# A change to a kernel

A Trainium2 kernel in Tile. Each change is traced through the code before it is run; then its result is given, and at the end why.

## The reference

~~~python
import numpy as np
def setup_inputs():
    batch, heads, seq, dim = 8, 12, 512, 64
    depth = int(np.log2(seq))
    return {
        "Q": np.random.randn(batch, heads, seq, dim).astype(np.float32),
        "K": np.random.randn(batch, heads, seq, dim).astype(np.float32),
        "V": np.random.randn(batch, heads, seq, dim).astype(np.float32),
    }
def reference(Q: np.ndarray, K: np.ndarray, V: np.ndarray) -> np.ndarray:
    batch, heads, seq, dim = Q.shape
    scale = 1.0 / np.sqrt(dim)
    mask = np.zeros((seq, seq))
    for i in range(seq):
        mask[i, i] = 1
        parent = i
        while parent > 0:
            parent = (parent - 1) // 2
            mask[i, parent] = 1
    scores = np.einsum('bhqd,bhkd->bhqk', Q, K) * scale
    scores = scores + (1 - mask) * (-1e9)
    weights = np.exp(scores - np.max(scores, axis=-1, keepdims=True))
    weights = weights / (np.sum(weights, axis=-1, keepdims=True) + 1e-10)
    return np.einsum('bhqk,bhkd->bhqd', weights, V).astype(np.float32)
import numpy as _np_drawn
_drawn = setup_inputs
def setup_inputs():
    _np_drawn.random.seed(105976188)
    return _drawn()
~~~

## The kernel

This version passes the check below.

~~~python
from contextlib import ExitStack
import numpy as np
import ml_dtypes
import concourse.bass as bass
import concourse.tile as tile
from concourse import bass_utils, mybir
from concourse._compat import with_exitstack
CODE = 2048.0
CODE_ROWS = 40
NOUT = 22
BEHIND = 56
UNITS = (
    ("A", 0), ("B", 0), ("L", 3), ("L", 1), ("A", 3), ("B", 3),
    ("T", 0), ("T", 3), ("T", 2), ("T", 1),
    ("A", 2), ("B", 2), ("L", 0), ("L", 2), ("A", 1), ("B", 1),
)
ROWS = {"T": 0, "L": 32, "A": 64, "B": 96}
WUNITS = (
    ("A", 3), ("B", 3), ("L", 1), ("L", 3), ("A", 0), ("B", 0),
    ("T", 1), ("T", 3), ("T", 0), ("T", 2),
    ("A", 2), ("B", 2), ("L", 0), ("L", 2), ("A", 1), ("B", 1),
)
MIXED = {1: 0, 3: 1, 0: 2, 2: 3}
LEAVES = {3: 0, 0: 1, 2: 2, 1: 3}
TOP = 6
TILE2 = (0, 12, 10, 2)
WTILE2 = (2, 12, 10, 0)
SELF = (2, 3, 2, 3)
ORDER = (2, 0, 3, 1)
PLACE = (1, 3, 0, 2)
VTILE = ((0, 0), (1, 0), (2, 0), (1, 1), (2, 1))
WVTILE = ((0, 0), (1, 0), (1, 1), (2, 0), (2, 1))
def _psum_unit(u):
    return 9 * (u % 2) + u // 2
def _slot_layout(t):
    found = sorted((_psum_unit(u), ROWS[kind]) for u, (kind, s) in enumerate(UNITS) if s == t)
    return [r for _, r in found], [u for u, _ in found]
def _rows(kind, parity):
    if parity and kind in "AB":
        return 64 + "AB".index(kind) + 2 * np.arange(32)
    return ROWS[kind] + np.arange(32)
def _nodes(u0, units=UNITS, parity=False):
    return np.concatenate([4 * _rows(kind, parity) + t for kind, t in units[u0:u0 + 4]])
def _path(n):
    return [1.0 if c == "1" else -1.0 for c in bin(n + 1)[3:]]
def _mask_codes():
    k1 = np.zeros((64, 128), np.float32)
    q1 = np.zeros((64, 4, 128), np.float32)
    k2 = np.zeros((64, 128), np.float32)
    q2 = np.zeros((64, 4, 128), np.float32)
    k1w = np.zeros((64, 128), np.float32)
    k2w = np.zeros((64, 128), np.float32)
    def key(codes, row, bits, col, node):
        path = _path(node)
        assert len(path) <= bits
        codes[row:row + len(path), col] = np.array(path) * CODE
        codes[row + bits, col] = -len(path) * CODE
    def query(codes, row, bits, col, node):
        path = _path(node)[:bits]
        codes[(slice(row, row + len(path)),) + col] = path
        codes[(row + bits,) + col] = 1.0
    for c, node in enumerate(_nodes(TOP)):
        key(k1, 0, 7, c, node)
    for c, node in enumerate(_nodes(TOP, WUNITS)):
        key(k1w, 0, 7, c, node)
    for t in range(4):
        for c, node in enumerate(_nodes(TILE2[t])):
            key(k2, 10 * t, 9, c, node)
        for c, node in enumerate(_nodes(WTILE2[t], WUNITS, True)):
            key(k2w, 10 * t, 9, c, node)
        for p in range(128):
            node = 4 * p + t
            query(q1, 0, 7, (PLACE[t], p), node)
            if p >= 32:
                query(q2, 10 * (SELF[t] if p < 64 else t), 9, (PLACE[t], p), node)
    return np.concatenate([k1, q1.reshape(64, -1), k2, q2.reshape(64, -1), k1w, k2w], axis=1)
EYE = ((0, 1, 2), (2, 3, 2), (6, -2, -1), (0, 3, 2), (1, 2, 1))
def _eye_twice():
    return np.concatenate([np.eye(128, dtype=np.float32)] * 2, axis=1)
@with_exitstack
def kernel_body(
    ctx: ExitStack,
    tc: tile.TileContext,
    Q: bass.AP,
    K: bass.AP,
    V: bass.AP,
    out: bass.AP,
):
    nc = tc.nc
    B, H, S, D = Q.shape
    P = nc.NUM_PARTITIONS
    assert S == 512 and D == 64 and P == 128 and (B * H) % 4 == 0
    scale = float(1.0 / np.sqrt(D))
    NH = B * H
    NQ = NH // 4
    NP = 2 * NQ
    WIDE = 8
    KB, VB = 8, 16
    assert NH % VB == 0
    fp32 = mybir.dt.float32
    bf16 = mybir.dt.bfloat16
    int32 = mybir.dt.int32
    AF = mybir.ActivationFunctionType
    ALU = mybir.AluOpType
    Qr = Q.rearrange("b h (p t) d -> p (b h) (t d)", t=4)
    Kr = K.rearrange("b h (p t) d -> p (b h) (t d)", t=4)
    Qw, Kw = [
        x.rearrange("b (h2 hp) (r s) d -> (hp r) (b h2) (s d)", hp=2, s=8) for x in (Q, K)
    ]
    Vr = V.rearrange("b h (p t) d -> p (b h) (t d)", t=4)
    Or = out.rearrange("b h (p t) d -> p (b h) (t d)", t=4)
    perm_dram = nc.inline_tensor(_eye_twice().astype(ml_dtypes.bfloat16), name="tree_eye")
    code_dram = nc.inline_tensor(
        _mask_codes()[0:CODE_ROWS].astype(ml_dtypes.bfloat16), name="tree_codes"
    )
    ctx.enter_context(tc.manual_schedule())
    consts = ctx.enter_context(tc.tile_pool(name="consts", bufs=1))
    loads = ctx.enter_context(tc.tile_pool(name="loads", bufs=4))
    vloads = ctx.enter_context(tc.tile_pool(name="vloads", bufs=3))
    work = ctx.enter_context(tc.tile_pool(name="work", bufs=4))
    etpool = ctx.enter_context(tc.tile_pool(name="etpool", bufs=3))
    small = ctx.enter_context(tc.tile_pool(name="small", bufs=4))
    opool = ctx.enter_context(tc.tile_pool(name="opool", bufs=NOUT))
    psS = ctx.enter_context(tc.tile_pool(name="psS", bufs=1, space=bass.MemoryType.PSUM))
    psT = ctx.enter_context(tc.tile_pool(name="psT", bufs=1, space=bass.MemoryType.PSUM))
    psO = ctx.enter_context(tc.tile_pool(name="psO", bufs=1, space=bass.MemoryType.PSUM))
    ptile = consts.tile([P, 256], bf16)
    codes = consts.tile([P, 1536], bf16)
    first = {}
    for name, src in (("K", Kr), ("Q", Qr)):
        first[name] = consts.tile([P, 2, 4, D], fp32, name=f"first{name}")
    def first_load(eng, name, src):
        eng.dma_start(
            out=first[name][:, :, :, :].rearrange("p h t d -> p h (t d)"), in_=src[:, 0:2, :]
        )
    first_load(nc.sync, "K", Kr)
    nc.scalar.dma_start(out=ptile[:, :], in_=perm_dram.ap())
    first_load(nc.scalar, "Q", Qr)
    nc.sync.dma_start(out=codes[0:CODE_ROWS, :], in_=code_dram.ap())
    eye = ptile[:, 0:256]
    def eye_blocks(first, x, y):
        return bass.AP(
            eye.tensor, eye.offset + 32 * first,
            [list(eye.ap[0]), [32 * x, 2], [32 * y, 2], [1, 32]],
        )
    qperm, *perms = [eye_blocks(*e) for e in EYE]
    k1code = codes[:, 0:128]
    q1code = codes[:, 128:640]
    k2code = codes[:, 640:768]
    q2code = codes[:, 768:1280]
    k1wide = codes[:, 1280:1408]
    k2wide = codes[:, 1408:1536]
    idle = consts.tile([P, 512], bf16)
    nc.vector.memset(idle[:, :], 0.0)
    warm = small.tile([P, 1], fp32, name="warm")
    nc.vector.memset(warm[:, :], 0.0)
    nc.scalar.activation(out=warm[:, :], in_=warm[:, :], func=AF.Exp, scale=scale)
    nc.scalar.copy(out=codes[64:64 + CODE_ROWS, 0:1280], in_=codes[0:CODE_ROWS, 0:1280])
    NV = 2
    NE = 3
    vts, e2s = [], []
    for n in range(NE):
        e2_n = consts.tile([P, 2, 4, 128], bf16, name=f"e2_{n}")
        nc.vector.memset(e2_n[:, :, :, 0:32], 0.0)
        e2s.append(e2_n)
    for n in range(NV):
        vt_n = [
            consts.tile([P, VB, k, D + 2], bf16, name=f"vt{n}_{part}")
            for part, k in enumerate((1, 2, 2))
        ]
        for vt_part in vt_n:
            nc.vector.memset(vt_part[:, :, :, D:D + 1], 1.0)
        vts.append(vt_n)
    qsts, ksts, vsts = {}, {}, {}
    issued = {(name, h) for name in ("kst", "qst") for h in (0, 1)}
    qTs, kTs, kqs, obs, ets, ofs = {}, {}, {}, {}, {}, {}
    ktp = psT.tile([P, 32, 32], bf16, name="ktp")
    qtp = psT.tile([P, 32, 32], bf16, name="qtp")
    def load(kept, pool, name, size, src, h0, n):
        b = h0 // size
        issued.update((name, h) for h in range(h0, h0 + n))
        if b not in kept:
            kept[b] = pool.tile([P, size, 4, D], bf16, name=name)
        return nc.gpsimd.dma_start(
            out=kept[b][:, h0 % size:h0 % size + n, :, :].rearrange("p h t d -> p h (t d)"),
            in_=src[:, h0:h0 + n, :],
        )
    def load_qk(kept, name, narrow, wide, h0, n):
        if h0 < 2 * WIDE:
            return load(kept, loads, name, KB, narrow, h0, n)
        b = h0 // KB
        issued.update((name, h) for h in range(h0, h0 + n))
        if b not in kept:
            kept[b] = loads.tile([P, KB, 4, D], bf16, name=name)
        return nc.gpsimd.dma_start(
            out=kept[b][:, h0 % KB:h0 % KB + n, :, :].rearrange(
                "p (g x) t d -> p g (x t d)", x=2
            ),
            in_=wide[:, h0 // 2:(h0 + n) // 2, :],
        )
    def load_k(h0, n):
        return load_qk(ksts, "kst", Kr, Kw, h0, n)
    def load_q(h0, n):
        return load_qk(qsts, "qst", Qr, Qw, h0, n)
    def head(i, a):
        return 2 * i + a if i < WIDE else 4 * (i // 2) + i % 2 + 2 * a
    def load_v(h0, n):
        assert h0 + n <= VB
        issued.update((part, h) for part in ("upper", "even", "odd") for h in range(h0, h0 + n))
        return load(vsts, vloads, "vst", VB, Vr, h0, n)
    def load_rows(o, *names):
        if o not in vsts:
            vsts[o] = vloads.tile([P, VB, 4, D], bf16, name="vst")
        for name in names:
            p0, n, row, step = {"even": (0, 32, 64, 2), "odd": (32, 32, 65, 2), "upper": (64, 64, 0, 1)}[name]
            issued.update((name, h) for h in range(VB * o, VB * o + VB))
            nc.gpsimd.dma_start(
                out=vsts[o][p0:p0 + n, :, :, :].rearrange("p h t d -> p h (t d)"),
                in_=Vr[row:row + step * (n - 1) + 1:step, VB * o:VB * o + VB, :],
            )
    def needs(part, o, h0, h1, *names):
        assert all((name, VB * o + h) in issued for name in names for h in range(h0, h1)), (part, o)
        issued.update(("vt", part, VB * o + h) for h in range(h0, h1))
    def stepped(src, step):
        return bass.AP(
            src.tensor, src.offset, [list(src.ap[0]), list(src.ap[1]), [step * D, 2], [1, D]]
        )
    def spread(copy, o, part, h0, h1):
        vt, vst = vts[o % NV], vsts[o]
        if o:
            h = slice(h0, h1)
            if part in range(6, 10):
                needs(part, o, h0, h1, "upper")
                j = part - 6
                src = vst[64:96, h, WUNITS[TOP + j][1], :]
                dst = vt[0][32 * j:32 * j + 32, h, 0, 0:D]
            elif part == "M":
                needs(part, o, h0, h1, "upper", "even", "odd")
                src, dst = vst[:, h, 2:4, :], vt[2][:, h, :, 0:D]
            elif part == "X":
                assert all(("vt", "M", VB * o + k) in issued for k in range(h0, h1))
                needs(part, o, h0, h1, "upper")
                src, dst = vst[96:128, h, 0:2, :], vt[2][64:96, h, :, 0:D]
            elif part == "Y":
                needs(part, o, h0, h1, "even", "odd")
                src, dst = vst[0:64, h, 0:2, :], vt[1][64:128, h, :, 0:D]
            else:
                needs(part, o, h0, h1, "upper")
                q, slot = {"Z0": (0, 1), "Z1": (32, 3)}[part]
                src = stepped(vst[96:128, h, slot, :], -1)
                dst = vt[1][q:q + 32, h, :, 0:D]
        elif part < 4:
            needs(part, o, h0, h1, "upper")
            pair, slot, step = ((2, 0, 3), (2, 2, -1), (1, 3, -3), (1, 1, 1))[part]
            src = stepped(vst[32:64, h0:h1, slot, :], step)
            dst = vt[pair][32 * part:32 * part + 32, h0:h1, :, 0:D]
        elif part < 6:
            needs(part, o, h0, h1, "even", "odd")
            r = part - 4
            src = vst[64:128, h0:h1, r:3 + r:2, :]
            dst = vt[1 + r][64 * r:64 * r + 64, h0:h1, :, 0:D]
        else:
            needs(part, o, h0, h1, "upper")
            j = part - 6
            src = vst[0:32, h0:h1, UNITS[TOP + j][1], :]
            dst = vt[0][32 * j:32 * j + 32, h0:h1, 0, 0:D]
        if copy != nc.vector.tensor_copy:
            dst, src = dst.bitcast(int32), src.bitcast(int32)
        return copy(out=dst, in_=src)
    PARTS = ((0, 1, 2, 3, 4, 5, 6, 7, 8, 9), ("M", "X", "Y", "Z0", "Z1", 6, 7, 8, 9))
    def spread_top(o, h0=0, h1=VB):
        for part in range(6, 10):
            spread(nc.gpsimd.tensor_copy, o, part, h0, h1)
    def spread_pool(*pieces):
        for piece in pieces:
            spread(nc.gpsimd.tensor_copy, *piece)
    q1wide, q2wide = [q.rearrange("p (c u) -> p u c", u=2) for q in (q1code, q2code)]
    def transpose_one(dst, i, a, t, units, st, perm):
        step = units[1] - units[0]
        if units[2] - units[1] == step:
            dst = dst[64 * a:64 * a + 64, units[0]:units[3] + 1:step, :]
        else:
            gap = units[2] - units[0]
            dst = dst[64 * a:64 * a + 64, units[0]:units[0] + 2 * gap, :].rearrange(
                "p (x y) c -> p x y c", x=2
            )[:, :, 0:2, :]
        h = head(i, a)
        nc.tensor.transpose(out=dst, in_=st[h // KB][:, h % KB, t, :], identity=perm)
    def narrow_copy(i, k, src):
        src = bass.AP(src.tensor, src.offset, [list(src.ap[0]), [32, 8], [9 * 32, 2], [1, 32]])
        nc.vector.tensor_copy(
            out=kqs[i][:, k, 0:16, :].rearrange("p (x y) c -> p x y c", y=2), in_=src
        )
    def narrow_k(i):
        for t in range(4):
            for a in range(2):
                transpose_one(ktp, i, a, t, _slot_layout(t)[1], ksts, perms[t])
        kqs[i] = kq = work.tile([P, 2, 20, 32], bf16, name="kq")
        kTs[i] = kq[:, 0, 0:16, :]
        qTs[i] = kq[:, 1, 0:16, :].rearrange("p (t u) c -> p t (u c)", t=4)
        narrow_copy(i, 0, ktp)
    def narrow_q(i):
        for x, t in enumerate(ORDER):
            for a in range(2):
                transpose_one(
                    qtp, i, a, t, [2 * x, 2 * x + 1, 2 * x + 9, 2 * x + 10], qsts, qperm,
                )
        narrow_copy(i, 1, qtp)
    def columns(src, first, *dims):
        src = src[:, first:first + 1]
        return bass.AP(src.tensor, src.offset, [list(src.ap[0])] + [list(d) for d in dims])
    def slots(st, i):
        return st[2 * i // KB].rearrange("p (g x) t d -> p g (x t) d", x=2)
    def wide_k(i):
        kp = ktp.rearrange("p u c -> p (u c)")
        st = slots(ksts, i)
        for u in range(2):
            for t in range(4):
                mixed = 64 * MIXED[t] + 32 * u
                leaves = 512 + 64 * LEAVES[t] + 32 * u
                for a in range(2):
                    nc.tensor.transpose(
                        out=columns(
                            kp[64 * a:64 * a + 64, :], mixed, (256, 2), (leaves - mixed, 2), (1, 32)
                        ),
                        in_=st[:, 2 * i % KB // 2 + a, 4 * u + t, :],
                        identity=ptile[:, 0:128],
                    )
        kk = work.tile([P, 2, 20, 32], bf16, name="kq")
        flat = kk.rearrange("p b u c -> p (b u c)")
        for b in range(2):
            kTs[i + b] = kk[:, b, :, :]
        nc.vector.tensor_copy(
            out=columns(flat, 32 * TOP, (640, 2), (32, 4), (2, 16), (1, 2)),
            in_=columns(kp, 0, (256, 2), (64, 4), (1, 16), (32, 2)),
        )
        nc.vector.tensor_copy(
            out=columns(flat, 64, (320, 4), (32, 2), (2, 16), (1, 2)),
            in_=columns(kp, 16, (128, 4), (64, 2), (1, 16), (32, 2)),
        )
        nc.vector.tensor_copy(
            out=columns(flat, 0, (320, 4), (128, 2), (1, 64)),
            in_=columns(kp, 512, (128, 4), (64, 2), (1, 64)),
        )
    def wide_q(i):
        qp = qtp.rearrange("p u c -> p (u c)")
        halves = qp.rearrange("p (b c) -> p b c", b=2)
        st = slots(qsts, i)
        for u in range(2):
            for x, t in enumerate(ORDER):
                c = 256 * u + 64 * x
                for a in range(2):
                    nc.tensor.transpose(
                        out=halves[64 * a:64 * a + 64, :, c:c + 64],
                        in_=st[:, 2 * i % KB // 2 + a, 4 * u + t, :],
                        identity=ptile[:, 0:128],
                    )
        qq = work.tile([P, 2, 20, 32], bf16, name="kq")
        for b in range(2):
            qTs[i + b] = qq[:, b, 0:16, :].rearrange("p (t u) c -> p t (u c)", t=4)
        nc.vector.tensor_copy(
            out=qq[:, :, 0:16, :].rearrange("p b u c -> p b (u c)"), in_=halves
        )
    def turn(name, i):
        heads = [head(i + b, a) for b in range(2 if i >= WIDE else 1) for a in range(2)]
        assert all((name, h) in issued for h in heads), (name, i)
        {"kst": (narrow_k, wide_k), "qst": (narrow_q, wide_q)}[name][i >= WIDE](i)
        return i + (2 if i >= WIDE else 1)
    def keys(i, a, u):
        return kTs[i][64 * a:64 * a + 64, u:u + 4, :].rearrange("p u c -> p (u c)")
    def scores1(i):
        sp = psS.tile([P, 2, 512], fp32, name="s1")
        for a in range(2):
            nc.tensor.matmul(
                out=sp[:, a, :],
                lhsT=(k1code if i < WIDE else k1wide)[64 * a:64 * a + CODE_ROWS, :],
                rhs=(q1code[64 * a:64 * a + CODE_ROWS, :] if i < WIDE
                     else q1wide[64 * a:64 * a + CODE_ROWS, :, :]),
                start=True, stop=False,
            )
        for a in range(2):
            nc.tensor.matmul(
                out=sp[:, a, :], lhsT=keys(i, a, TOP),
                rhs=qTs[i][64 * a:64 * a + 64, :, :].rearrange("p t c -> p (t c)"),
                start=False, stop=True,
            )
        et = etpool.tile([P, 2, 4, 128], bf16, name="e1")
        nc.scalar.activation(
            out=et[:, :, :, :].rearrange("p a t c -> p (a t c)"),
            in_=sp[:, :, :].rearrange("p a c -> p (a c)"),
            func=AF.Exp, scale=scale,
        ) if i < WIDE else nc.scalar.activation(
            out=et[:, :, :, :].rearrange("p a t (r u) -> p a (t r) u", u=2),
            in_=sp[:, :, :].rearrange("p a (u c) -> p a c u", u=2),
            func=AF.Exp, scale=scale,
        )
        ets[i] = et
    def scores2_wide(i):
        sp = psS.tile([P, 2, 4, 128], fp32, name="s2")
        flat = sp[:, :, :, :].rearrange("p a t c -> p a (t c)").rearrange(
            "p a (u c) -> p a u c", u=2
        )
        qT = qTs[i].rearrange("p t c -> p (t c)").rearrange("p (u c) -> p u c", u=2)
        for a in range(2):
            nc.tensor.matmul(
                out=flat[:, a, :, :].rearrange("p u (t c) -> p u t c", t=4)[:, :, :, 16:64],
                lhsT=k2wide[64 * a:64 * a + CODE_ROWS, :],
                rhs=q2wide[64 * a:64 * a + CODE_ROWS, :, :].rearrange(
                    "p u (t c) -> p u t c", t=4
                )[:, :, :, 16:64],
                start=True, stop=False,
            )
        for t, lo, hi in ((2, 16, 96), (0, 96, 128), (3, 144, 224), (1, 224, 256)):
            for a in range(2):
                nc.tensor.matmul(
                    out=flat[:, a, :, lo:hi], lhsT=keys(i, a, WTILE2[t]),
                    rhs=qT[64 * a:64 * a + 64, :, lo:hi], start=False, stop=t == 1,
                    skip_group_check=t in (2, 3),
                )
        for a in range(2):
            nc.scalar.activation(
                out=e2s[i % NE][:, a, :, 32:128].rearrange("p t (r u) -> p t r u", u=2),
                in_=flat[:, a, :, :].rearrange("p u (t r) -> p t r u", t=4)[:, :, 16:64, :],
                func=AF.Exp, scale=scale,
            )
    def scores2(i):
        if i >= WIDE:
            return scores2_wide(i)
        sp = psS.tile([P, 2, 4, 128], fp32, name="s2")
        flat = sp[:, :, :, :].rearrange("p a t c -> p a (t c)")
        for a in range(2):
            nc.tensor.matmul(
                out=sp[:, a, :, 32:128], lhsT=k2code[64 * a:64 * a + CODE_ROWS, :],
                rhs=q2code[64 * a:64 * a + CODE_ROWS, :].rearrange(
                    "p (t c) -> p t c", t=4
                )[:, :, 32:128],
                start=True, stop=False,
            )
        for t, lo, hi in ((2, 32, 192), (0, 192, 256), (3, 288, 448), (1, 448, 512)):
            for a in range(2):
                nc.tensor.matmul(
                    out=flat[:, a, lo:hi], lhsT=keys(i, a, TILE2[t]),
                    rhs=qTs[i][64 * a:64 * a + 64, :, :].rearrange("p t c -> p (t c)")[:, lo:hi],
                    start=False, stop=t == 1, skip_group_check=t in (2, 3),
                )
        nc.scalar.activation(
            out=e2s[i % NE][:, :, :, 32:128].rearrange("p a t c -> p (a t) c"),
            in_=sp[:, :, :, 32:128].rearrange("p a t c -> p (a t) c"),
            func=AF.Exp, scale=scale,
        )
    def values(i):
        if i < NP - 1:
            obs[i] = ob = psO.tile([P, 2, 512], fp32, name="ob")
        else:
            obs[i] = ob = psS.tile([P, 2, 512], fp32, name="s1")
        e1, e2, vt = ets[i], e2s[i % NE], vts[(head(i, 0) // VB) % NV]
        vtile = VTILE if i < WIDE else WVTILE
        assert all(("vt", n, head(i, a)) in issued for n in PARTS[i >= WIDE] for a in range(2))
        def product(e, a, t, tile_v, lo=0, hi=128, **flags):
            nc.tensor.matmul(
                out=ob[lo:hi, a, 65 * t:65 * t + 65],
                lhsT=e[:, a, PLACE[t], lo:hi],
                rhs=vt[vtile[tile_v][0]][:, head(i, a) % VB, vtile[tile_v][1], 0:D + 1],
                **flags,
            )
        def halves(a):
            for t in (0, 1):
                product(e2, a, t, 1 + SELF[t], 0, 64, start=False, stop=t == 1)
                product(e2, a, t, 1 + t, 64, 128, start=False, stop=t == 1)
        for a in range(2):
            for t in range(4):
                product(e1, a, t, 0, start=t == 0, stop=False)
            for t in (2, 3):
                product(e2, a, t, 1 + t, start=False, stop=False)
            if i == NP - 1:
                halves(a)
        if i < NP - 1:
            for a in range(2):
                halves(a)
    def norm(i):
        q, r = divmod(i, 2)
        if r == 0:
            ofs[q] = opool.tile([P, 4, 4, D], fp32, name="of")
        o4 = obs[i][:, :, 0:260].rearrange("p a (t c) -> p a t c", c=D + 1)
        rec = small.tile([P, 2, 4, 1], fp32, name="rec")
        for a, n in ((0, 2),) if i < NP - 1 else ((0, 1), (1, 1)):
            nc.vector.reciprocal(out=rec[:, a:a + n, :, :], in_=o4[:, a:a + n, :, D:D + 1])
            nc.vector.tensor_tensor(
                out=ofs[q][:, head(i, a) % 4:head(i, a + n - 1) % 4 + 1:head(i, 1) - head(i, 0), :, :],
                in0=o4[:, a:a + n, :, 0:D],
                in1=rec[:, a:a + n, :, :].to_broadcast([P, n, 4, D]),
                op=ALU.mult,
            )
    def store(eng, q, h0=0, n=4, step=1):
        return eng.dma_start(
            out=Or[:, 4 * q + h0:4 * q + h0 + step * (n - 1) + 1:step, :],
            in_=ofs[q][:, h0:h0 + step * (n - 1) + 1:step, :, :].rearrange(
                "p h t d -> p h (t d)"
            ),
        )
    APART, APART_AT, APART_ROWS, FEW_ROWS = 19, 41, 60, 12
    def store_rows(eng, q, h0, *bounds):
        for p0, p1 in zip(bounds, bounds[1:]):
            eng.dma_start(
                out=Or[p0:p1, 4 * q + h0:4 * q + h0 + 2, :],
                in_=ofs[q][p0:p1, h0:h0 + 2, :, :].rearrange("p h t d -> p h (t d)"),
            )
    def store_apart():
        store_rows(nc.sync, APART, 0, 0, APART_ROWS, P)
    def pool_program():
        ops = [
            (load_k, 2, 2), (load_q, 2, 2), (load_v, 0, 4), (load_v, 4, 4),
            (load_k, 4, 2), (load_k, 6, 2), (load_q, 4, 2), (load_k, 8, 4),
            (load_q, 6, 2), (load_q, 8, 4), (load_v, 8, 8), (load_k, 12, 4),
            (load_q, 12, 4), (load_k, 16, 4), (load_rows, 1, "upper"),
            (load_q, 16, 4), (load_rows, 1, "even"), (load_k, 20, 4), (load_rows, 1, "odd"),
            (load_q, 20, 4), (load_k, 24, 8), (load_q, 24, 4), (load_rows, 2, "upper"),
            (load_q, 28, 4), (load_k, 32, 4), (load_rows, 2, "even", "odd"),
            (load_q, 32, 8), (load_k, 36, 4), (load_rows, 3, "upper"),
            (load_k, 40, 8), (load_rows, 3, "even", "odd"),
            (load_q, 40, 8), (spread_top, 2, 0, 16), (spread_top, 3, 0, 4), (load_q, 48, 4),
            (spread_top, 3, 4, 8), (load_k, 48, 8), (load_q, 52, 4), (spread_top, 3, 8, 12),
            (load_rows, 4, "upper"), (spread_top, 3, 12, 16),
        ]
        loaded, stored = 72, 0
        for h in range(56, NH, KB):
            top = [(spread_top, h // VB + 0)] if h % VB == 8 and 4 <= h // VB + 0 < NH // VB else []
            ops += [(load_k, h, KB)] + top + [(load_q, h, KB)]
            while loaded < min(h + 32, NH):
                names = ("even", "odd") if loaded % VB else ("upper",)
                ops.append((load_rows, loaded // VB) + names)
                loaded += KB
            if top:
                o = h // VB
                ops.append((spread_pool, (o, "X", 0, 16), (o, "Z1", 8, 16)))
            while 4 * stored + 4 + BEHIND <= h + KB:
                ops.append((store, nc.gpsimd, stored))
                stored += 1
        for q in range(stored, NQ - 2):
            if q == APART:
                ops.append((store_rows, nc.gpsimd, q, 2, 0, FEW_ROWS, P))
            else:
                ops.append((store, nc.gpsimd, q))
        return ops
    def ready(op, i):
        f, args = op[0], op[1:]
        if f in (load_k, load_q):
            return 2 * (i + 3) >= args[0] + args[1] - 4 * KB
        if f is load_v:
            return True
        if f is load_rows:
            return 2 * i >= VB * (args[0] - 2)
        if f is spread_pool:
            return 2 * i >= VB * (args[0][0] + 1 - NV) + 6
        if f is spread_top:
            return 2 * i >= VB * (args[0] + 1 - NV)
        return 2 * i >= 4 * (args[1] + 1)
    BY_VECTOR = {
        0: [(0, 2, 0, 8), (0, 7, 0, 4), (0, 1, 0, 8), (0, 6, 0, 8), (0, 3, 0, 8), (0, 9, 0, 8)],
        1: [(0, 0, 4, 8)],
        2: [(0, 7, 4, 16), (0, 4, 8, 12)],
        3: [(0, 5, 8, 16), (0, 2, 8, 16), (0, 3, 8, 16)],
        4: [(0, 0, 8, 16)],
        5: [(0, 9, 12, 16)],
        6: [(0, 4, 12, 16)],
        7: [(1, "M", 0, 8), (1, "Y", 0, 8), (1, 7, 0, 8)],
        8: [(1, "X", 0, 8), (1, 8, 0, 8), (1, 9, 0, 8)],
        9: [(1, "M", 8, 16)],
        10: [(1, "Y", 8, 16), (1, 7, 8, 16)],
        11: [(1, "X", 8, 16), (1, 8, 8, 16)],
        12: [(2, "M", 0, 8)],
        14: [(2, "M", 8, 16), (2, "X", 0, 8)],
        15: [(2, "Y", 0, 8)],
        16: [(2, "Y", 8, 16), (2, "X", 8, 16)],
        18: [(3, "M", 0, 8)],
        20: [(3, "M", 8, 16)],
        21: [(3, "X", 0, 8)],
        22: [(3, "Y", 0, 8)],
        23: [(3, "X", 8, 16)],
        24: [(3, "Y", 8, 16)],
    }
    BY_SCALAR = {
        0: [(0, 8, 0, 8), (0, 5, 0, 8), (0, 0, 0, 4), (0, 4, 0, 8)],
        3: [(0, 8, 8, 16), (0, 6, 8, 16)],
        4: [(0, 9, 8, 12), (0, 1, 8, 16)],
        6: [(1, 6, 0, 8)],
        7: [(1, "Z0", 0, 8)],
        8: [(1, "Z1", 0, 8)],
        9: [(1, 6, 8, 16)],
        10: [(1, "Z0", 8, 16)],
        11: [(1, "Z1", 8, 16)],
        12: [(1, 9, 8, 16)],
        13: [(2, "Z0", 0, 8)],
        14: [(2, "Z0", 8, 16)],
        15: [(2, "Z1", 0, 8)],
        16: [(2, "Z1", 8, 16)],
        19: [(3, "Z0", 0, 8)],
        20: [(3, "Z0", 8, 16)],
        22: [(3, "Z1", 0, 8)],
        23: [(3, "Z1", 8, 16)],
    }
    STEADY_VECTOR = {0: [("M", 0, 8)], 2: [("M", 8, 16)], 4: [("Y", 0, 8)], 6: [("Y", 8, 16)]}
    STEADY_SCALAR = {1: [("Z0", 0, 8)], 3: [("Z0", 8, 16)], 5: [("Z1", 0, 8)]}
    def spread_by(copy, table, steady, i):
        o, j = divmod(i, 8)
        todo = table.get(i, [])
        if 4 <= o + 1 < NH // VB:
            todo = todo + [(o + 1,) + piece for piece in steady.get(j, [])]
        for args in todo:
            spread(copy, *args)
    program = pool_program()
    def pool(i):
        while program and ready(program[0], i):
            op = program.pop(0)
            op[0](*op[1:])
    def spin(name, n):
        pool, shape = (psS, [P, 2, 512]) if name == "s1" else (psO, [P, 2, 512])
        tile = pool.tile(shape, fp32, name=name)
        for _ in range(n):
            nc.tensor.matmul(
                out=tile[:, 0, :], lhsT=idle[:, 0:128], rhs=idle[:, :], start=True, stop=True
            )
    spin("s1", 9)
    for kept, name, src in ((ksts, "kst", "K"), (qsts, "qst", "Q")):
        kept[0] = loads.tile([P, KB, 4, D], bf16, name=name)
        nc.vector.tensor_copy(out=kept[0][:, 0:2, :, :], in_=first[src][:, :, :, :])
    FIRST = ['KSQ', 'SXKQXDVAKQ', 'SVKQ', 'SKQAV', 'KSVXQA', 'SAKQVDW', 'SKDVQ', 'SVD', 'SVDKQX']
    pool(-1)
    kdone, qdone = turn("kst", 0), turn("qst", 0)
    valued = False
    for i in range(NP + 1):
        steps = FIRST[i] if i < len(FIRST) else "SVK" if i % 2 else "SVQ"
        for step in steps:
            if step == "S" and i < NP:
                scores1(i)
                scores2(i)
            if step == "V" and i >= 1:
                values(i - 1)
                norm(i - 1)
                valued = True
            if step == "K" and kdone < NP:
                kdone = turn("kst", kdone)
            if step == "Q" and qdone < NP:
                qdone = turn("qst", qdone)
            if step == "W":
                nc.scalar.copy(
                    out=codes[64:64 + CODE_ROWS, 1280:1536], in_=codes[0:CODE_ROWS, 1280:1536]
                )
            if step == "X":
                spin("s1" if valued else "ob", 2)
            if step == "D":
                spread_by(nc.vector.tensor_copy, BY_VECTOR, STEADY_VECTOR, i)
            if step == "A":
                spread_by(nc.scalar.copy, BY_SCALAR, STEADY_SCALAR, i)
        if "D" not in steps:
            spread_by(nc.vector.tensor_copy, BY_VECTOR, STEADY_VECTOR, i)
        if "A" not in steps:
            spread_by(nc.scalar.copy, BY_SCALAR, STEADY_SCALAR, i)
        pool(i)
        if i == APART_AT:
            store_apart()
        if i >= NP - 3 and i < NP:
            store(nc.sync, (i - 1) // 2, (i - 1) % 2, 2, 2)
    assert not program
    store(nc.sync, NQ - 1, 1, 1)
    store(nc.scalar, NQ - 1, 3, 1)
_INS = ['Q', 'K', 'V']
_OUTS = [((8, 12, 512, 64), 'float32')]
def kernel(**inputs):
    import numpy as _np
    import concourse.bacc as _bacc
    import concourse.tile as _tile
    from concourse import mybir as _mybir
    from concourse.bass_utils import run_bass_kernel_spmd as _run
    nc = _bacc.Bacc("TRN2", target_bir_lowering=False, num_devices=1)
    arrays, args = {}, []
    for name in _INS:
        a = _np.ascontiguousarray(inputs[name])
        if a.dtype.kind in "iu":
            a = a.astype(_np.int64)
        arrays[f"in_{name}_dram"] = a
        args.append(nc.dram_tensor(f"in_{name}_dram", a.shape, _mybir.dt.from_np(a.dtype), kind="ExternalInput").ap())
    for i, (shape, dtype) in enumerate(_OUTS):
        dt = _mybir.dt.from_np(_np.dtype(dtype))
        args.append(nc.dram_tensor(f"out_{i}_dram", shape, dt, kind="ExternalOutput").ap())
    with _tile.TileContext(nc) as tc:
        kernel_body(tc, *args)
    r = _run(nc, [arrays], core_ids=[0])
    got = tuple(r.results[0][f"out_{i}_dram"] for i in range(len(_OUTS)))
    return got[0]
~~~

## The check

Each version is built for the chip and then run in the instruction-level simulator with its race detector on. The run must end, and the outputs must be finite and agree with the reference within bounds. A version can fail by a data race, a semaphore race, a deadlock, NaN or inf, wrong values, a read of memory that it has not written, or a refusal by the build. The simulator fills memory that was never written with NaN and refuses most reads of bytes that still belong to an earlier tile. Tile gives a tile its slot at its first write; tiles of one tag take their slots in the order in which the code first writes them, while other ready work may be reordered; a deadlock over slots is found when the kernel is built.

## Change 1, to the kernel above

~~~diff
--- before.py
+++ after.py
@@ -7,6 +7,7 @@
 from concourse._compat import with_exitstack
 CODE = 2048.0
 CODE_ROWS = 40
+E2 = 320
 NOUT = 22
 BEHIND = 56
 UNITS = (
@@ -150,6 +151,7 @@
     q2code = codes[:, 768:1280]
     k1wide = codes[:, 1280:1408]
     k2wide = codes[:, 1408:1536]
+    q2far = consts.tile([P, 384], bf16)
     idle = consts.tile([P, 512], bf16)
     nc.vector.memset(idle[:, :], 0.0)
     warm = small.tile([P, 1], fp32, name="warm")
@@ -160,8 +162,10 @@
     NE = 3
     vts, e2s = [], []
     for n in range(NE):
-        e2_n = consts.tile([P, 2, 4, 128], bf16, name=f"e2_{n}")
-        nc.vector.memset(e2_n[:, :, :, 0:32], 0.0)
+        e2_n = consts.tile([P, 4, E2], bf16, name=f"e2_{n}")
+        nc.vector.memset(e2_n[:, :, 0:32], 0.0)
+        nc.vector.memset(e2_n[:, :, 64:128], 0.0)
+        nc.vector.memset(e2_n[:, :, 192:224], 0.0)
         e2s.append(e2_n)
     for n in range(NV):
         vt_n = [
@@ -274,7 +278,7 @@
     def spread_pool(*pieces):
         for piece in pieces:
             spread(nc.gpsimd.tensor_copy, *piece)
-    q1wide, q2wide = [q.rearrange("p (c u) -> p u c", u=2) for q in (q1code, q2code)]
+    q1wide = q1code.rearrange("p (c u) -> p u c", u=2)
     def transpose_one(dst, i, a, t, units, st, perm):
         step = units[1] - units[0]
         if units[2] - units[1] == step:
@@ -395,34 +399,39 @@
             func=AF.Exp, scale=scale,
         )
         ets[i] = et
+    def exp2(i, cols):
+        e2 = e2s[i % NE]
+        for first, n, to in ((32, 96, 224), (96, 32, 32), (128, 64, 128)):
+            dst = e2[:, :, to:to + n]
+            nc.scalar.activation(
+                out=dst if i < WIDE else dst.rearrange("p x (r u) -> p x r u", u=2),
+                in_=cols(first, n), func=AF.Exp, scale=scale,
+            )
     def scores2_wide(i):
         sp = psS.tile([P, 2, 4, 128], fp32, name="s2")
-        flat = sp[:, :, :, :].rearrange("p a t c -> p a (t c)").rearrange(
-            "p a (u c) -> p a u c", u=2
-        )
+        flat = sp[:, :, :, :].rearrange("p a t c -> p a (t c)")
+        half = flat.rearrange("p a (x u c) -> p a x u c", x=2, u=2)
         qT = qTs[i].rearrange("p t c -> p (t c)").rearrange("p (u c) -> p u c", u=2)
         for a in range(2):
             nc.tensor.matmul(
-                out=flat[:, a, :, :].rearrange("p u (t c) -> p u t c", t=4)[:, :, :, 16:64],
+                out=flat[:, a, :].rearrange("p (y c) -> p y c", c=64)[:, :, 16:64],
                 lhsT=k2wide[64 * a:64 * a + CODE_ROWS, :],
-                rhs=q2wide[64 * a:64 * a + CODE_ROWS, :, :].rearrange(
-                    "p u (t c) -> p u t c", t=4
-                )[:, :, :, 16:64],
+                rhs=q2far[64 * a:64 * a + CODE_ROWS, :],
                 start=True, stop=False,
             )
         for t, lo, hi in ((2, 16, 96), (0, 96, 128), (3, 144, 224), (1, 224, 256)):
             for a in range(2):
                 nc.tensor.matmul(
-                    out=flat[:, a, :, lo:hi], lhsT=keys(i, a, WTILE2[t]),
+                    out=half[:, a, lo // 128, :, lo % 128:lo % 128 + hi - lo],
+                    lhsT=keys(i, a, WTILE2[t]),
                     rhs=qT[64 * a:64 * a + 64, :, lo:hi], start=False, stop=t == 1,
                     skip_group_check=t in (2, 3),
                 )
-        for a in range(2):
-            nc.scalar.activation(
-                out=e2s[i % NE][:, a, :, 32:128].rearrange("p t (r u) -> p t r u", u=2),
-                in_=flat[:, a, :, :].rearrange("p u (t r) -> p t r u", t=4)[:, :, 16:64, :],
-                func=AF.Exp, scale=scale,
-            )
+        units = sp.rearrange("p a t c -> p (a t c)").rearrange("p (x u c) -> p x c u", x=4, u=2)
+        wide = {32: 16, 96: 80, 128: 96}
+        def cols(first, n):
+            return units[:, :, wide[first]:wide[first] + n // 2, :]
+        exp2(i, cols)
     def scores2(i):
         if i >= WIDE:
             return scores2_wide(i)
@@ -443,11 +452,9 @@
                     rhs=qTs[i][64 * a:64 * a + 64, :, :].rearrange("p t c -> p (t c)")[:, lo:hi],
                     start=False, stop=t == 1, skip_group_check=t in (2, 3),
                 )
-        nc.scalar.activation(
-            out=e2s[i % NE][:, :, :, 32:128].rearrange("p a t c -> p (a t) c"),
-            in_=sp[:, :, :, 32:128].rearrange("p a t c -> p (a t) c"),
-            func=AF.Exp, scale=scale,
-        )
+        units = sp.rearrange("p a t c -> p (a t c)").rearrange("p (x c) -> p x c", x=4)
+        narrow = {32: 32, 96: 160, 128: 192}
+        exp2(i, lambda first, n: units[:, :, narrow[first]:narrow[first] + n])
     def values(i):
         if i < NP - 1:
             obs[i] = ob = psO.tile([P, 2, 512], fp32, name="ob")
@@ -456,27 +463,32 @@
         e1, e2, vt = ets[i], e2s[i % NE], vts[(head(i, 0) // VB) % NV]
         vtile = VTILE if i < WIDE else WVTILE
         assert all(("vt", n, head(i, a)) in issued for n in PARTS[i >= WIDE] for a in range(2))
-        def product(e, a, t, tile_v, lo=0, hi=128, **flags):
+        def product(lhsT, a, t, tile_v, **flags):
             nc.tensor.matmul(
-                out=ob[lo:hi, a, 65 * t:65 * t + 65],
-                lhsT=e[:, a, PLACE[t], lo:hi],
+                out=ob[:, a, 65 * t:65 * t + 65], lhsT=lhsT,
                 rhs=vt[vtile[tile_v][0]][:, head(i, a) % VB, vtile[tile_v][1], 0:D + 1],
                 **flags,
             )
-        def halves(a):
-            for t in (0, 1):
-                product(e2, a, t, 1 + SELF[t], 0, 64, start=False, stop=t == 1)
-                product(e2, a, t, 1 + t, 64, 128, start=False, stop=t == 1)
-        for a in range(2):
+        def first_tile(a):
             for t in range(4):
-                product(e1, a, t, 0, start=t == 0, stop=False)
-            for t in (2, 3):
-                product(e2, a, t, 1 + t, start=False, stop=False)
-            if i == NP - 1:
-                halves(a)
-        if i < NP - 1:
+                product(e1[:, a, PLACE[t], :], a, t, 0, start=t == 0, stop=False)
+        def second_tiles(a):
+            for t, at, tile_v in (
+                (2, 192, 2), (3, 192, 3), (0, 0, SELF[0]), (0, 64, 0), (1, 0, SELF[1]), (1, 64, 1)
+            ):
+                product(
+                    e2[:, 2 * a + PLACE[t] // 2, at:at + 128], a, t, 1 + tile_v,
+                    start=False, stop=(t, at) == (1, 64),
+                )
+        if i == NP - 1:
             for a in range(2):
-                halves(a)
+                first_tile(a)
+                second_tiles(a)
+        else:
+            for a in range(2):
+                first_tile(a)
+            for a in range(2):
+                second_tiles(a)
     def norm(i):
         q, r = divmod(i, 2)
         if r == 0:
@@ -646,6 +658,14 @@
                 nc.scalar.copy(
                     out=codes[64:64 + CODE_ROWS, 1280:1536], in_=codes[0:CODE_ROWS, 1280:1536]
                 )
+                for u in range(2):
+                    for x in range(2):
+                        nc.scalar.copy(
+                            out=q2far.rearrange("p (x u y c) -> p x u y c", x=2, u=2, y=2)[
+                                0:104, x, u, :, :],
+                            in_=q2code.rearrange("p (x y c u) -> p x u y c", x=2, y=2, u=2)[
+                                0:104, x, u, :, 16:64],
+                        )
             if step == "X":
                 spin("s1" if valued else "ob", 2)
             if step == "D":
~~~

### Trace

1. Hunks in order.
   - `E2 = 320`: a width constant.
   - `q2far = consts.tile([P, 384], bf16)`: new constant tile, 768 bytes per partition.
   - `e2_n` goes from `[P, 2, 4, 128]` to `[P, 4, E2]`, with three VectorE memsets per tile.
   - `q2wide` is dropped; `q1wide` stays.
   - `exp2` is new: three ScalarE activations from tag `s2` into `e2s[i % NE]`.
   - `scores2_wide`: the column order inside each `s2` bank changes, and the code matmul's rhs becomes `q2far`.
   - `scores2` (narrow): the single activation is replaced by `exp2`.
   - `values`: the half products become full 128-column products over windows of e2, and the loops are regrouped.
   - Step `W`: four ScalarE copies from `q2code` to `q2far`, rows 0:104.

2. Space. Old bytes per partition: opool 22 x 4096 = 90112; consts 512 + 3072 + 4096 + 1024 + 6144 + 21120 = 35968; loads 8 x 4096 = 32768; vloads 3 x 8192 = 24576; work 4 x 2560 = 10240; etpool 6144; small about 256. That makes about 200064. The growth is 768 + 3 x 512 = 2304, giving about 202368. The Trainium skill's SBUF page puts usable space at about 208 KiB, 212992 bytes. Roughly 10 KiB remain, so space does not refuse the build.

3. Does e2 cover its windows? Memsets write 0:32, 64:128 and 192:224. `exp2` writes 224:320, 32:64 and 128:192. The union is 0:320 with no overlap. `values` takes 128 columns at 192 (32 zeros, then 96 exps), at 0 (32 zeros, 32 exps, 64 zeros) and at 64 (64 zeros, 64 exps). Every column is written before use, and later trips rewrite only the exp ranges, so the zeros survive reuse of the three tiles.

4. Does each window hold the right slot? `PLACE = (1, 3, 0, 2)`, so x = 0 holds t=2 then t=0, and x = 1 holds t=3 then t=1. Row `2 * a + PLACE[t] // 2` gives 2a for t=2 and t=0, and 2a+1 for t=3 and t=1. For i = 0, `narrow` = {32: 32, 96: 160, 128: 192} picks columns 32..128 of the even place, then 32..64 and 64..128 of the odd place. These land at 224, 32 and 128, matching the windows. Shapes [P,4,96], [P,4,32] and [P,4,64] agree on both sides, and the narrow code matmul covers 32:128 of all four places.

5. Tiles of V. The old code used `1 + SELF[t]` for output rows 0:64 and `1 + t` for 64:128. The new one uses window 0 with `SELF[0]` and `SELF[1]`, window 64 with 0 and 1, then adds 1. Rows outside each half get zero times V, and V is fully written by the `PARTS` assertion. For t=2 and t=3 it passes 2 and 3 plus one, as before. The arithmetic is the same.

6. Accumulation in `ob`. `start=t == 0` opens each bank once through e1; the other e1 products meet cleared bits and overwrite. All e2 products add over 128 rows, and the last, `(t, at) == (1, 64)`, carries stop. The regular loop does both first tiles, then both second tiles; i = 95 does them per bank in `s1`. The two banks are independent, so regrouping clears nothing live.

7. Wide scores at i = 8. `half` makes a bank column x*256 + u*128 + c. For t=2, lo = 16 gives x 0, c 16..96; for t=0, 96..128; for t=3, 144 gives x 1, c 16..96; for t=1, 96..128. The rhs runs over u then c, as the output does. The code output `(y c)` with c = 64, slice 16:64, has order (x, u, place parity, c), 8 x 48 = 384 elements, matching `q2far`. Each bank is 2 KiB and a output stays in one bank.

8. Wide exp. `units` has x = 4, c = 128, u = 2. Offsets 16, 80 and 96 take 48, 16 and 32 values of c, which is 96, 32 and 64 outputs after interleaving u. Columns 64..80, which have no code, are never read. This agrees with the narrow layout.

9. Is `q2far` written before the wide phase? `FIRST[5] = 'SAKQVDW'` runs step `W` at i = 5; the first `scores2_wide` is at i = 8. Tile orders the PE read after these ScalarE writes. Destination `(x u y c)` has 2*2*2*48 = 384; source `(x y c u)` has place = 2x + y and query 2c + u, c 16:64. The column mapping is right.

10. Which rows do those copies read? `q2code` is `codes[:, 768:1280]`, and the copies take `0:104`. Writers of `codes`: the DMA to `codes[0:CODE_ROWS, :]`, rows 0:40; the early copy to `codes[64:64 + CODE_ROWS, 0:1280]`, rows 64:104; and step `W`'s own copy to rows 64:104, columns 1280:1536. No memset covers `codes`, and no other line names it as an output.

11. Rows 40..63 of columns 768:1280 are therefore never written. Does any line keep the copy off them? The slice `0:104` starts at partition 0 and is one contiguous dim 0, so it contains them. The matmuls use only `64 * a:64 * a + CODE_ROWS`, rows 0:40 and 64:104, so the junk rows of `q2far` reach no product and the output would be numerically right. That does not close the read itself: the ScalarE copy consumes 24 partitions that hold the simulator's NaN fill and writes NaN onward into `q2far`. The first copy, x = 0, u = 0, already does so, and no schedule avoids it.

12. Neighbouring reads. The earlier copies name `codes[0:CODE_ROWS, ...]`, exactly 40 written rows, and the matmuls stop at row 104; the wide reading of 0:104 is new. Dropping `q2wide` leaves no reader of that name.

13. Weighing. Layout, V tiles, PSUM groups and space agree. The one fault is the read of `codes` rows 40..63 in step `W` at i = 5, certain on every schedule. Because the check counts a read of unwritten memory as failure, the forecast is a refusal there, before any wrong output. The remaining doubt is whether NaN bytes that never reach a product are tolerated, or are reported as NaN on the way.

Verdict before the run: it reads memory that it has not written, or goes out of bounds (chance of passing: 22 in 100).

### Result

The version read memory that it had not written, or went out of bounds.

~~~text
RuntimeError: Attempt to read data for sbuf tensor codes_88 (id: 7) accessed memory that's partially uninitialized
~~~

## Trying a fix

Step 11 found this fault. The message's `codes_88` (id 7) is the `codes` tile, and "partially uninitialized" fits `0:104`: rows 40 to 63 lie between two written blocks. A repair must read only `CODE_ROWS` rows at 0 and 64, the rows that the matmuls use.

~~~diff
--- before.py
+++ after.py
@@ -660,10 +660,10 @@
                 )
                 for u in range(2):
-                    for x in range(2):
+                    for x, r in ((0, 0), (0, 64), (1, 0), (1, 64)):
                         nc.scalar.copy(
                             out=q2far.rearrange("p (x u y c) -> p x u y c", x=2, u=2, y=2)[
-                                0:104, x, u, :, :],
+                                r:r + CODE_ROWS, x, u, :, :],
                             in_=q2code.rearrange("p (x y c u) -> p x u y c", x=2, y=2, u=2)[
-                                0:104, x, u, :, 16:64],
+                                r:r + CODE_ROWS, x, u, :, 16:64],
                         )
             if step == "X":
~~~

Eight copies replace four, and each reads 40 rows written by the DMA or by the early ScalarE copy. Together they fill every row and all 384 columns that the code matmuls read from `q2far`. No tile grows, so the space total stands. The risk left is a second fault in the wide phase from i = 8, which the failed run may not have reached; its column order and windows recount correctly. Chance of passing: 88 in 100.

The patched version passed the check.

The run confirms that band-limited copies pass, through the wide phase too; the patched version was not run on a chip. The patch cures the fault: the unwritten rows are no longer read, not merely hidden from the check. It keeps the whole change, the `q2far` layout included, and gives up only the count of copies, eight for four. A repair need not keep the copies off rows 40 to 63, as the try says it must: a memset of all of `codes` ahead of its DMA would give those rows a writer (not run).

## Why change 1 failed

The rule comes from the check: a ScalarE copy may not read bytes that nothing wrote, even if the result is unused. Before the change, the code matmuls of `scores2_wide` read the query codes in place through `q2wide`, whose slices kept to the written bands.

A chip would likely give the right output (not run): the copy keeps each partition's data in its own partition, and the junk rows reach no product. Only the checker objects.

The trace in hindsight. The forecast was right, by the true cause. Steps 10 and 11 decided it. Recounted against the code, the space total of 202368 bytes, the e2 windows over 0:320, the bank columns, the 8 x 48 = 384 elements and the place of step `W` in `FIRST` all hold. One detail is false: step 6 puts the per-bank order at i = 95, but `NP` is 2 * 24 = 48, so the branch `i == NP - 1` is i = 47; the verdict does not rest on it. The result settles the doubt left in step 13: the simulator stops at the read itself, so the NaN that step 11 has the copy write onward into `q2far` was never written. The pass of the patched version agrees with the rest of steps 3 to 9 in the simulator; it proves nothing about the chip.

To carry over. When a read is added of a tile that separate writes fill, list each writer's rows and columns and compare them with the slice that is read; a single slice spanning two written bands also reads the gap between them, even if nothing later uses those values.
